# A transformer block with attention, state-space and mixture-of-experts branches

A Trainium2 kernel in Tile, and a series of changes to it. Each change is traced through the code, then its result is given.

The kernel runs 256 tokens of width 2048 through modulated normalisation, three mixing branches, a gated merge and a sixteen-expert feed-forward layer. Weights stream from HBM into rotating SBUF tiles; TensorE accumulates products in PSUM, and ScalarE and VectorE evacuate them. In the expert phase the generator `gather` builds each expert's token tile `X` from three BF16 parts in `h2`, while `unit` multiplies `X` by the streamed weights and calls `between()` to place jobs of the next expert among the matmuls. Tile derives every semaphore from the order in which the code writes and reads tiles, and `tc.issue_after` adds ordering edges on one engine. A final runtime loop serves experts that were sent more tokens than one tile of 64 holds.

## The inputs

The reference program's inputs, by name, type and shape:

~~~text
x: float32 [1, 256, 2048]
c: float32 [1, 2048]
w_ada: float32 [1, 2048, 12288]
b_ada: float32 [1, 12288]
g_norm_mix: float32 [1, 2048]
w_in: float32 [1, 2048, 11796]
b_fgate: float32 [1, 4]
g_q_fox: float32 [1, 128]
g_k_fox: float32 [1, 128]
conv_w: float32 [1, 4, 1536]
conv_b: float32 [1, 1536]
dt_bias: float32 [1, 16]
a_log: float32 [1, 16]
d_skip: float32 [1, 16]
g_ssm_norm: float32 [1, 1024]
w_branch_sb: float32 [1, 512, 2048]
w_branch_fox: float32 [1, 512, 2048]
w_branch_ssm: float32 [1, 1024, 2048]
w_out: float32 [1, 2048, 2048]
g_norm_ffn: float32 [1, 2048]
w_router: float32 [2048, 16]
b_router: float32 [16]
w_e_gate: float32 [1, 16, 2048, 1024]
w_e_up: float32 [1, 16, 2048, 1024]
w_e_down: float32 [1, 16, 1024, 2048]
~~~

## The kernel

This version passes the check below. Parts that the changes do not touch are left out, as marked.

~~~python
import math
from contextlib import ExitStack, contextmanager, nullcontext
import concourse.bass as bass
import concourse.tile as tile
from concourse import mybir
from concourse.masks import make_identity
from concourse._compat import with_exitstack
F32 = mybir.dt.float32
F32R = mybir.dt.float32r
BF16 = mybir.dt.bfloat16
U32 = mybir.dt.uint32
I32 = mybir.dt.int32
AF = mybir.ActivationFunctionType
ALU = mybir.AluOpType
AX = mybir.AxisListType
PSUM = bass.MemoryType.PSUM
DRAM = bass.MemoryType.DRAM
P = 128
D = 2048
KD = D // P
S = 256
NT = S // P
EPS = 1e-6
NH = 4
SSM_H = 16
SSM_I = 1024
CONV = 1536
NE = 16
FF = 1024
CAP = 64
C_SBQ, C_SBK, C_SBV = 0, 512, 1024
C_FXQ, C_FXK, C_FXV, C_FXF = 1536, 2048, 2560, 3072
C_Z, C_XBC, C_DT, C_GATE = 3076, 4100, 5636, 5652
SCALE = 128 ** -0.5
NEG = -1.0e30
ADA1 = 1.1
ADA2 = 0.85
NAT = 3
ROT2 = 12
GR = ((0, 4), (4, 8), (8, 16))
MODN = (2, 2, 4, 4, 4)
MODR = (1.0, 1.2)
NRAWC = 1
NRAW2 = 3
NM = 4
NRAWB = 1
NRAW = 6
# ... lines 48 to 54 left out
):
# ... lines 56 to 62 left out
    def open_pool(**kw):
        st = ctx.enter_context(ExitStack())
        return st, st.enter_context(tc.tile_pool(**kw))
    const = ctx.enter_context(tc.tile_pool(name="const", bufs=1, side="left"))
    wraw = ctx.enter_context(tc.tile_pool(name="wraw", bufs=NRAW, side="left"))
    wspl = ctx.enter_context(tc.tile_pool(name="wspl", bufs=3, side="left"))
# ... lines 69 to 71 left out
    ident = const.tile([P, P], F32)
    make_identity(nc, ident)
    ones = const.tile([P, P], F32)
    dve.memset(ones, 1.0)
    def tri(name, op, on, scale=1, width=P, dt=F32, pl=None, bufs=None):
        t = (pl or ui).tile([P, width], dt, name=name, bufs=bufs)
        pool.memset(t, on)
        pool.affine_select(out=t[:, 0:P], in_=t[:, 0:P], pattern=[[scale, P]], compare_op=op,
                           fill=0.0, base=0, channel_multiplier=-scale)
        return t
# ... lines 82 to 84 left out
    nones = ui.tile([P, P], F32)
    dve.memset(nones, -1.0)
    ogt = ui.tile([P, 2 * P], F32)
    dve.memset(ogt[:, 0:P], 1.0)
    dve.tensor_copy(ogt[:, P:2 * P], gt)
    negm = ui.tile([P, P], F32)
# ... lines 91 to 93 left out
    R_GS, R_CB, R_CW, R_GQ, R_GK = 32, 40, 52, 100, 101
    crow = pre.tile([KD, P], F32)
    sp.dma_start(out=crow, in_=c[0].rearrange("(k p) -> k p", p=P))
    rows = pre.tile([P, 2, P], F32)
# ... lines 98 to 106 left out
    colt = ui.tile([P, 2, P], F32)
    cols = colt[:, 0, :]
    def bcast_row(name, src, n):
        t = const.tile([P, n], F32, name=name)
        pool.dma_start(out=t, in_=src.rearrange("(o n) -> o n", o=1).to_broadcast([P, n]))
        return t
# ... lines 113 to 117 left out
    iota = const.tile([P, 2 * CAP], F32)
    pool.iota(iota.rearrange("p (a s) -> p a s", s=CAP), pattern=[[0, 2], [1, CAP]], base=1,
              channel_multiplier=0, allow_small_or_imprecise_dtypes=True)
    ecnt = const.tile([P, NE], F32)
    pool.iota(ecnt, pattern=[[-1, NE]], base=NE, channel_multiplier=0,
              allow_small_or_imprecise_dtypes=True)
    id2 = const.tile([P, P], F32)
    for i in range(2):
        dve.tensor_tensor(id2[:, i * CAP:(i + 1) * CAP], ident[:, 0:CAP], ident[:, CAP:P], op=ALU.add)
    modT = const.tile([P, 2, KD], F32)
    badT = colt[:, 1, 0:2 * KD].rearrange("p (v k) -> p v k", k=KD)
    g1T = colt[:, 1, 2 * KD:3 * KD]
    cs = const.tile([P, KD], F32)
    scl_m = const.tile([P, KD], F32)
    dram = ctx.enter_context(tc.tile_pool(name="dram", bufs=1, space=DRAM))
    sumd = dram.tile([4, D], F32)
    rowd = dram.tile([4, D], F32)
    lately = [None] * 3
    @contextmanager
    def behind_lately():
        with tc.issue_after(lately[0].ins), tc.issue_after(lately[1].ins), tc.issue_after(lately[2].ins):
            yield
    def split_w(raw, n=1024):
        ws = wspl.tile([P, 2, 1024], F32R, name="ws")
        h, l = ws[:, 0, :], ws[:, 1, :]
        lately[0] = act.copy(h[:, 0:n], raw)
        lately[1] = dve.tensor_tensor(l[:, 0:n], raw, h[:, 0:n].bitcast(F32), op=ALU.subtract)
        return h, l
    def split_to(h, l, src):
        act.copy(h, src)
        dve.tensor_tensor(l, src, h.bitcast(F32), op=ALU.subtract)
    def rsqrt(p, name, ms, n):
        v = p.tile([P, n], F32, name=name + "_v")
        rsqrt.first = dve.tensor_scalar(v, ms, EPS, None, op0=ALU.add)
        r = p.tile([P, n], F32, name=name + "_r")
        rsqrt.root = act.activation(r, v, AF.Sqrt)
        dve.reciprocal(r, r)
        u = p.tile([P, n], F32, name=name + "_u")
        dve.tensor_tensor(u, r, r, op=ALU.mult)
        dve.tensor_tensor(u, u, v, op=ALU.mult)
        dve.tensor_scalar(u, u, -0.5, 1.5, op0=ALU.mult, op1=ALU.add)
        dve.tensor_tensor(r, r, u, op=ALU.mult)
        return r
    rot = [[wraw] * NRAW, 0]
    RAWNAME = {wspl: "ws"}
    def rotate(pools):
        old, n = rot
        k = n % len(old)
        kept = [pl for pl in old[k:] + old[:k] if pl in pools]
        more = list(pools)
        for pl in kept:
            more.remove(pl)
        rot[:] = [kept + more, 0]
    def raw_tile(pl=None):
        if pl is None:
            pl = rot[0][rot[1] % len(rot[0])]
            rot[1] += 1
        t = pl.tile([P, 2048], F32, name=RAWNAME.get(pl, "wr"))
        return t
    def load_w(view, k0, nk, c0, cn, pl=None):
        t = raw_tile(pl)
        v = t[:, 0:nk * cn].rearrange("p (k n) -> p k n", n=cn)
        sp.dma_start(out=v, in_=view[:, k0:k0 + nk, c0:c0 + cn])
        return t
# ... lines 182 to 186 left out
    def mx():
        pl = mx_pools[nmx[0] % len(mx_pools)]
        nmx[0] += 1
        t = pl.tile([P, 512], F32, name="mx")
        return t
# ... lines 192 to 194 left out
    def cols_prep(i):
        ps = mx()
        pe.transpose(ps[:, 0:P], rows[:, i, :], ident)
        dve.tensor_copy(colt[:, i, :], ps[:, 0:P])
# ... lines 199 to 230 left out
    def ada_rest():
        for v in (2, 4, 3, 5):
            for q in range(2):
                ac = ad.tile([P, 1024], F32, name="acc_r", bufs=2)
# ... lines 235 to 244 left out
                for i in range(2):
                    red = ad.tile([P, 512], F32, name="red")
# ... lines 247 to 250 left out
            mr = ad.tile([KD, 3, P], F32, name="red")
# ... lines 252 to 261 left out
    def ada_need(*vs):
        while not ada_have.issuperset(vs):
            next(ada_step.gen, 0)
    class Every:
        def __init__(self, gen):
            self.gen, self.t = gen, 0.0
        def __call__(self, n):
            self.t += n
            while self.t >= 1 and next(self.gen, 0) != 0:
                self.t -= 1
    ada_step = Every(ada_rest())
    def mm_tok(ps, xH, xL, kx, wH, wL, first, last, ts=range(NT)):
        for t in ts:
            o = ps[t] if isinstance(ps, list) else ps[:, t, :]
            a, b = xH[:, kx, t * P:(t + 1) * P], xL[:, kx, t * P:(t + 1) * P]
            pe.matmul(o, lhsT=a, rhs=wH, start=first, stop=False)
            pe.matmul(o, lhsT=a, rhs=wL, start=False, stop=False)
            lately[2] = pe.matmul(o, lhsT=b, rhs=wH, start=False, stop=last)
    def mm_ch(ps, nb, xH, xL, kx, wH, wL, first, last):
        for b in range(nb):
            o = ps[:, b, :]
            a, l = wH[:, b * P:(b + 1) * P], wL[:, b * P:(b + 1) * P]
            pe.matmul(o, lhsT=a, rhs=xH[:, kx, :], start=first and b % 2 == 0, stop=False,
                      skip_group_check=True)
            pe.matmul(o, lhsT=a, rhs=xL[:, kx, :], start=False, stop=False, skip_group_check=True)
            pe.matmul(o, lhsT=l, rhs=xH[:, kx, :], start=False, stop=last, skip_group_check=True)
    def as_mode(ps, mode):
        return ps if mode == "tok" else ps.rearrange("p t (b s) -> p (t b) s", s=S)
    def mm_part(pv, mode, raw, k0, nk, xH, xL, kfirst, klast):
        for h0 in range(0, nk, 2):
            wH, wL = split_w(raw[:, h0 * 512:(h0 + 2) * 512])
            for j in range(2):
                k = k0 + h0 + j
                a, l = wH[:, j * 512:(j + 1) * 512], wL[:, j * 512:(j + 1) * 512]
                if mode == "tok":
                    mm_tok(pv, xH, xL, k, a, l, k == kfirst, k == klast)
                else:
                    mm_ch(pv, 4, xH, xL, k, a, l, k == kfirst, k == klast)
    def mm_full(pv, mode, raw, k0, nk, xT, kfirst, klast):
        for j in range(nk):
            k = k0 + j
            w = raw[:, j * 512:(j + 1) * 512]
            if mode == "tok":
                for t in range(NT):
                    pe.matmul(pv[:, t, :], lhsT=xT[:, k, t * P:(t + 1) * P], rhs=w, start=k == kfirst,
                              stop=k == klast)
            else:
                for b in range(4):
                    pe.matmul(pv[:, b, :], lhsT=w[:, b * P:(b + 1) * P], rhs=xT[:, k, :],
                              start=k == kfirst and b % 2 == 0, stop=k == klast, skip_group_check=True)
    def dn_tile(pl):
        t = pl.tile([P, 2, 512], F32, name="dn")
        return t
    def project(view, ks, c0, mode, xH, xL, ada):
        pv = as_mode(dn_tile(dn_pool), mode)
        for k0 in range(ks[0], ks[1], 4):
            nk = min(4, ks[1] - k0)
            raw = load_w(view, k0, nk, c0, 512)
            mm_part(pv, mode, raw, k0, nk, xH, xL, ks[0], ks[1] - 1)
            ada()
        return pv
    hH = h_pool.tile([P, KD, S], F32R)
    hL = h_pool.tile([P, KD, S], F32R)
# ... lines 325 to 327 left out
    U = ui.tile([P, 12, S + 4], F32)
    z = ui.tile([P, NT, SSM_I], F32)
    pool.memset(U[:, :, 0:4], 0.0)
    fqT = fi.tile([P, NH, S], F32)
    fkT = fi.tile([P, NH, S], F32)
    fv = fi.tile([P, NT, 512], F32)
    qT = si.tile([P, NH, S], F32)
    kT = si.tile([P, NH, S], F32)
    v = si.tile([P, NT, 512], F32)
# ... lines 337 to 340 left out
    yT = pre.tile([P, KD, S], F32)
    def evac(dst, pv, g):
        if g == 0:
            act.copy(dst, pv)
        else:
            dve.tensor_tensor(dst, pv, dst, op=ALU.add)
    def modulation():
        k0 = 0
        for n in MODN:
            acc = pre.tile([P, 2, n * P], F32, name="acc", bufs=2)
            yield from ada_cols(k0 * P, n * P, acc, araw if k0 else None,
                                {0: rx_first, 3: dg_last} if k0 == 0 else {})
            dve.scalar_tensor_tensor(scl_m[:, k0:k0 + n], modT[:, 1, k0:k0 + n], 1.0,
# ... lines 354 to 360 left out
    xt = [araw.tile([P, D], F32, name="wr") for _ in range(NT)]
    for t in range(NT):
        sp.dma_start(out=xt[t], in_=x_v[:, t, :])
    msx = pre.tile([P, NT], F32)
    with tc.issue_after(silu.ins):
        for t in range(NT):
            act.activation(yT[:, 8 * t:8 * t + 8, :].rearrange("p k s -> p (k s)"), xt[t],
                           AF.Square, scale=D ** -0.5, accum_out=msx[:, t:t + 1])
    rx = rsqrt(pre, "rx", msx, NT)
    rx_first = rsqrt.first
    dg = U[:, 11, 4:S + 4].rearrange("p (t s) -> p t s", s=P)
    for t in range(NT):
        dg_last = dve.tensor_scalar(dg[:, t, :], ident, rx[:, t:t + 1], None, op0=ALU.mult)
    for k2 in range(KD // 2):
        ps = mx()
        for j in range(2):
            for t in range(NT):
                pe.matmul(ps[:, j * S + t * P:j * S + (t + 1) * P],
                          lhsT=xt[t][:, (2 * k2 + j) * P:(2 * k2 + j + 1) * P], rhs=dg[:, t, :],
                          start=True, stop=True)
        act.copy(yT[:, 2 * k2:2 * k2 + 2, :], ps.rearrange("p (k s) -> p k s", s=S))
    made = [0]
    mods = modulation()
    def first_set(g):
# ... lines 385 to 387 left out
        while k0 < kb:
            while made[0] <= k0:
                next(mods, 0)
            n = min(4, min(made[0], kb) - k0)
            for pv, (c0, m, _) in zip(tiles, set_sb):
# ... lines 393 to 400 left out
    def other_set(g, st, ada):
        for c0, m, dst in st:
            evac(dst, project(w_in_v, GR[g], c0, m, hH, hL, ada), g)
    def proj(c0, mode, ada):
        return project(w_in_v, (0, KD), c0, mode, hH, hL, ada)
    mod_step = Every(mods)
    NG = len(GR)
    for g in range(NG - 1):
        first_set(g)
        for st in (set_fx, set_xbc, set_z):
            other_set(g, st, lambda: mod_step(MODR[g]))
    first_set(NG - 1)
    cols_prep(0)
# ... lines 414 to 420 left out
    def out_tiles(n, k):
        op, out_pool = open_pool(name="out" + n, bufs=1, side="right")
        outps.append(op)
        oH[n] = out_pool.tile([P, k, S], F32R, name="oH" + n)
        oL[n] = out_pool.tile([P, k, S], F32R, name="oL" + n)
    out_tiles("sb", 4)
    sbp, sb = open_pool(name="sbp", bufs=1, side="right")
    Z = sb.tile([P, NH, 384], F32)
    sp_ = sb.tile([P, NH, 384], F32)
    ls = sb.tile([P, NH, 384], F32)
# ... lines 431 to 440 left out
    def keep_past(t3):
        for c0 in (0, S):
            pool.affine_select(out=t3[:, :, c0:c0 + P], in_=t3[:, :, c0:c0 + P],
                               pattern=[[0, NH], [1, P]], compare_op=ALU.is_gt, fill=0.0,
                               base=0, channel_multiplier=-1)
# ... lines 446 to 454 left out
    def weighted_values(name, wT, vt):
        for h in range(NH):
            ps = mx()
            pe.matmul(ps[:, 0:S], lhsT=vt[:, 0, h * P:(h + 1) * P], rhs=wT[:, h, 0:S],
                      start=True, stop=False)
            pe.matmul(ps[:, P:S], lhsT=vt[:, 1, h * P:(h + 1) * P], rhs=wT[:, h, S:384],
                      start=False, stop=True)
            split_to(oH[name][:, h, :], oL[name][:, h, :], ps[:, 0:S])
    weighted_values("sb", ls, v)
    sbp.close()
    sip.close()
    other_set(NG - 1, set_fx, lambda: ada_step(ADA1))
    out_tiles("fx", 4)
    fxp, fx = open_pool(name="fxp", bufs=1, side="right")
# ... lines 469 to 479 left out
    smT = fx.tile([P, S], F32)
    act.copy(smT, ps_sm[:, 0:S])
    ps = mx()
    for t in range(NT):
        pe.transpose(ps[:, t * P:(t + 1) * P], smT[:, t * P:(t + 1) * P], ident)
    pst = ps[:, 0:S].rearrange("p (t n) -> p t n", n=P)
    sm = ui.tile([P, NT, 20], F32)
    smx = ui.tile([P, NT, 20], F32)
    smt = ui.tile([P, NT, 20], F32)
    smu = ui.tile([P, NT, 20], F32)
    dve.tensor_tensor(smx[:, :, 0:4], pst[:, :, 0:4],
                      fb_b.rearrange("p (o n) -> p o n", o=1).to_broadcast([P, NT, 4]), op=ALU.add)
    dve.tensor_scalar(smx[:, :, 0:4], smx[:, :, 0:4], -1.0, None, op0=ALU.mult)
    dve.tensor_tensor(smx[:, :, 4:20], pst[:, :, 4:20],
                      dtb_b.rearrange("p (o n) -> p o n", o=1).to_broadcast([P, NT, SSM_H]), op=ALU.add)
    sm_abs = act.activation(smt, smx, AF.Abs)
    act.activation(smt, smt, AF.Exp, scale=-1.0)
# ... lines 497 to 505 left out
    lf = ui.tile([P, NT, NH], F32)
    dve.tensor_scalar(lf, sm[:, :, 0:4], -1.0, None, op0=ALU.mult)
    dt_ = sm[:, :, 4:20]
    la = ui.tile([P, NT, SSM_H], F32)
    with tc.issue_after(sm_abs.ins):
        act.activation(alog_b, alog_b, AF.Exp)
    dve.scalar_tensor_tensor(la, dt_, -1.0,
                             alog_b.rearrange("p (o n) -> p o n", o=1).to_broadcast([P, NT, SSM_H]),
                             op0=ALU.mult, op1=ALU.mult)
    sq = fx.tile([P, NH, S], F32)
    gqs = const.tile([P, 1], F32)
    dve.tensor_scalar(gqs, cols[:, R_GQ:R_GQ + 1], SCALE, None, op0=ALU.mult)
    msq = fx.tile([P, 16], F32)
    for i, src in enumerate((fqT, fkT)):
        act.activation(sq, src, AF.Square, scale=P ** -0.5)
        for h2 in range(2):
            msp = mx()
            for j in range(4):
                pe.matmul(msp[:, j * P:(j + 1) * P],
                          lhsT=sq[:, 2 * h2 + j // 2, j % 2 * P:(j % 2 + 1) * P], rhs=ones, start=True,
                          stop=True)
            dve.tensor_copy(msq[:, i * 8 + h2 * 4:i * 8 + h2 * 4 + 4],
                            msp.rearrange("p (j s) -> p j s", s=P)[:, :, 0])
    rq = rsqrt(fx, "rq", msq, 16)
    for i, (src, g) in enumerate(((fqT, gqs), (fkT, cols[:, R_GK:R_GK + 1]))):
        for h2 in range(2):
            ps = mx()
            for j in range(4):
                n = i * 8 + h2 * 4 + j
                pe.matmul(ps[:, j * P:(j + 1) * P], lhsT=rq[:, n:n + 1].to_broadcast([P, P]), rhs=ident,
                          start=True, stop=True)
            sv = src[:, 2 * h2:2 * h2 + 2, :].rearrange("p h s -> p (h s)")
            dve.scalar_tensor_tensor(sv, sv, g, ps, op0=ALU.mult, op1=ALU.mult)
    pT = fx.tile([P, NH, 384], F32)
    fst = fx.tile([P, NH, NT, 3], F32)
    rg0 = fx.tile([P, NH, P], F32)
    rg1 = fx.tile([P, NH, S], F32)
# ... lines 543 to 545 left out
    for h in range(NH):
        pr = fx.tile([P, 384], F32, name="pr", bufs=2)
# ... lines 548 to 553 left out
        pe.matmul(ps[:, P:384], lhsT=le, rhs=rg1[:, h, :], start=False, stop=False)
        pe.matmul(ps[:, P:S], lhsT=ones, rhs=rg0[:, h, :], start=False, stop=False)
        pe.matmul(ps[:, S:384], lhsT=ident, rhs=negm, start=False, stop=True)
        for t, (a, b) in enumerate(((0, P), (P, 384))):
            m = fst[:, h, t, 0:1]
            dve.tensor_reduce(m, ps[:, a:b], axis=AX.X, op=ALU.max, negate=True)
            act.activation(pr[:, a:b], ps[:, a:b], AF.Exp, bias=m, accum_out=fst[:, h, t, 1:2])
            dve.reciprocal(fst[:, h, t, 2:3], fst[:, h, t, 1:2])
            dve.tensor_scalar(pr[:, a:b], pr[:, a:b], fst[:, h, t, 2:3], None, op0=ALU.mult)
        ps2 = mx()
        for a in range(3):
            pe.transpose(ps2[:, a * P:(a + 1) * P], pr[:, a * P:(a + 1) * P], ident)
        act.copy(pT[:, h, :], ps2[:, 0:384])
    weighted_values("fx", pT, fv)
    fxp.close()
    fip.close()
    other_set(NG - 1, set_xbc, lambda: ada_step(ADA1))
    out_tiles("ss", 8)
    smp, ss = open_pool(name="smp", bufs=1, side="right")
    for b in range(12):
        o = ss.tile([P, S], F32, name="cv", bufs=2)
# ... lines 575 to 581 left out
    xs = ss.tile([P, NT, SSM_I], F32)
    xdt = ss.tile([P, NT, SSM_I], F32)
    for t in range(NT):
        for b4 in range(2):
# ... lines 586 to 590 left out
            for dst, by in ((xdt, dt_[:, t, hl]), (xs, dsk_b[:, hl])):
                dve.tensor_tensor(dst[:, t, cl].rearrange("p (h q) -> p h q", q=64),
                                  ps.rearrange("p (h q) -> p h q", q=64),
                                  by.rearrange("p (h o) -> p h o", o=1).to_broadcast([P, 8, 64]), op=ALU.mult)
    cbm = ss.tile([P, 2, 384], F32)
    for g in range(2):
# ... lines 597 to 599 left out
        pe.matmul(ps[:, S:384], lhsT=Bt[:, P:S], rhs=Ct[:, P:S], start=True, stop=True)
        act.copy(cbm[:, g, :], ps[:, 0:384])
    for c0 in (0, S):
        pool.affine_select(out=cbm[:, :, c0:c0 + P], in_=cbm[:, :, c0:c0 + P],
                           pattern=[[0, 2], [1, P]], compare_op=ALU.is_ge, fill=0.0, base=0,
                           channel_multiplier=-1)
    other_set(NG - 1, set_z, lambda: ada_step(ADA1))
    act.activation(z, z, AF.Silu)
    for h8 in range(2):
        yp = [mx() for _ in range(NT)]
        for hh in range(8):
            h = h8 * 8 + hh
            R = ss.tile([P, 384], F32, name="R", bufs=2)
# ... lines 613 to 615 left out
            pe.matmul(ps[:, 0:S], lhsT=gt, rhs=R[:, 0:S], start=True, stop=False)
            pe.matmul(ps[:, P:S], lhsT=ones, rhs=R[:, S:384], start=False, stop=True)
            pe.matmul(ps[:, S:384], lhsT=gt, rhs=R[:, S:384], start=True, stop=True)
            M = ss.tile([P, 384], F32, name="M", bufs=3)
# ... lines 620 to 630 left out
    msy = ss.tile([P, NT], F32)
# ... lines 632 to 655 left out
    def m_tile(shape, dt):
        t = mt_pool.tile(shape, dt, name="m")
        return t
# ... lines 659 to 661 left out
    for n in range(4):
        merged = mg.tile([P, NT, 512], F32)
        for i, (name, wb, kb) in enumerate(branches):
            ps = proj(C_GATE + i * D + n * 512, "tok", lambda: ada_step(ADA2))
            sg = mg.tile([P, NT, 512], F32, name="sg")
            act.activation(sg, ps, AF.Sigmoid)
            ps = project(wb[0].rearrange("(k p) n -> p k n", p=P), (0, kb), n * 512, "tok",
                         oH[name], oL[name], lambda: ada_step(ADA2))
            if i == 0:
                dve.tensor_tensor(merged, ps, sg, op=ALU.mult)
# ... lines 672 to 699 left out
    x2 = x2_pool.tile([P, NT, D], F32)
    h2p, h2_pool = open_pool(name="h2p", bufs=1, side="right")
    h2 = [h2_pool.tile([P, NT, D], BF16, name=f"h2{i}") for i in range(3)]
    fnp, fn = open_pool(name="fnp", bufs=2, side="right")
    r2 = constb.tile([P, NT], F32, name="r2c")
    ident_b = constb.tile([P, P], BF16)
    pool.tensor_copy(ident_b, ident)
    shT = constb.tile([P, KD], F32)
    def row_bcast(dst, v, c0, c1):
        pool.dma_start(out=dst, in_=rowd[v:v + 1, c0:c1].to_broadcast([P, c1 - c0]))
    pool.dma_start(out=shT.rearrange("p (k j) -> p k j", j=2), in_=rowd[1].rearrange("(k p j) -> p k j", p=P, j=2))
    shsc = fn.tile([P, 2, KD], F32, bufs=1)
    wr = fn.tile([P, KD, NE], F32, bufs=1)
    act.dma_start(out=wr, in_=w_router.rearrange("(k p) e -> p k e", p=P))
    def router_prep():
        mr = fn.tile([KD, 2, P], F32, name="prep", bufs=1)
# ... lines 716 to 721 left out
        dve.tensor_tensor(wrA, wr,
                          shsc[:, 1, :].rearrange("p (k o) -> p k o", o=1).to_broadcast([P, KD, NE]),
                          op=ALU.mult)
        ps = mx()
# ... lines 726 to 728 left out
        col = fn.tile([NE, P], F32, name="prep", bufs=1)
        dve.tensor_copy(col, ps[0:NE, 0:1].to_broadcast([NE, P]))
        ps = mx()
        pe.transpose(ps[:, 0:NE], col, ident[0:NE, 0:NE])
        dve.tensor_copy(shr, ps[:, 0:NE])
    wrA = fn.tile([P, KD, NE], F32, bufs=1)
    shr = fn.tile([P, NE], F32, bufs=1)
# ... lines 736 to 739 left out
    def load_e(view, j=2):
        t = raw_tile()
        sp.dma_start(out=t.rearrange("p (j n) -> p j n", j=j), in_=view)
        return t
    w_out_v = w_out[0].rearrange("(k p) n -> p k n", p=P)
    mss = fn.tile([P, NT, 4], F32, bufs=1)
    le_b = tri("le_b", ALU.is_ge, 1.0, width=2 * P, dt=BF16, pl=fn, bufs=1)
    warm = fn.tile([P, 1], F32, bufs=1)
    dve.memset(warm, 1.0)
    lgp = mx()
    for n in range(4):
        c0, c1 = n * 512, (n + 1) * 512
        gch = fn.tile([P, 2, 512], F32, bufs=1)
# ... lines 753 to 775 left out
        if n == 0:
            with behind_lately():
                router_prep()
        if n == 3:
            act.activation(warm, warm, AF.Sqrt)
        def h2_first(t):
            vc = fn.tile([P, 512], F32, name="vc", bufs=2)
            dve.tensor_tensor(vc, x2[:, t, c0:c1], gch[:, 1, :], op=ALU.mult)
            act.copy(h2[0][:, t, c0:c1], vc)
            return vc
        def h2_rest(t, vc):
            dve.tensor_tensor(vc, vc, h2[0][:, t, c0:c1], op=ALU.subtract)
            act.copy(h2[1][:, t, c0:c1], vc)
            dve.tensor_tensor(h2[2][:, t, c0:c1], vc, h2[1][:, t, c0:c1], op=ALU.subtract)
        if n == 3:
            late_parts = []
        for t in range(NT):
            x2T = fn.tile([P, 4, P], F32, bufs=1)
            xc = x2[:, t, c0:c1]
            tmp = fn.tile([P, 512], F32, name="tmp", bufs=2)
# ... lines 796 to 800 left out
            act.activation(tmp, xc, AF.Square, scale=D ** -0.5, accum_out=mss[:, t, n:n + 1])
            cp = dve.tensor_copy if n == 3 and t == 1 else act.copy
            cp(x2T, pst.rearrange("p (k s) -> p k s", s=P))
            for b in range(4):
# ... lines 805 to 807 left out
        for t in range(NT):
            vc = h2_first(t)
            if n < 3:
                h2_rest(t, vc)
            else:
                late_parts.append(vc)
    ms2 = fn.tile([P, NT], F32)
    dve.tensor_reduce(ms2, mss, axis=AX.X, op=ALU.add)
    dve.tensor_copy(r2, rsqrt(fn, "r2", ms2, NT))
    with tc.issue_after(rsqrt.root.ins):
        act.activation(warm, warm, AF.Sigmoid)
    def b3(a, n):
        return a.rearrange("p (o n) -> p o n", o=1).to_broadcast([P, NT, n])
    def small(name, *shape, dt=F32, pl=fn):
        t = pl.tile([P] + list(shape), dt, name=name, bufs=1)
        return t
    lgs = fn.tile([NE, S], F32, name="tmp", bufs=2)
# ... lines 825 to 830 left out
    for t in range(NT):
        dve.scalar_tensor_tensor(aff[:, t, :], lg[:, t, :], r2[:, t:t + 1], shr, op0=ALU.mult,
                                 op1=ALU.add)
    sigm = act.activation(aff, aff, AF.Sigmoid)
    sel = small("sel", NT, NE)
    dve.tensor_tensor(sel, aff, b3(brt_b, NE), op=ALU.add)
# ... lines 837 to 843 left out
    def per_t(fn_):
        for t in range(NT):
            i = fn_(t)
        return i
    m4, o4 = small("m4", NT, 2), small("o4", NT, 4)
    dve.tensor_reduce(m4[:, :, 0], gs, axis=AX.X, op=ALU.max)
    per_t(lambda t: dve.scalar_tensor_tensor(o4[:, t, :], gs[:, t, :], m4[:, t, 0:1], ecnt[:, 0:4],
                                             op0=ALU.is_equal, op1=ALU.mult))
    dve.tensor_reduce(m4[:, :, 1], o4, axis=AX.X, op=ALU.max)
    per_t(lambda t: dve.tensor_scalar(o4[:, t, :], o4[:, t, :], m4[:, t, 1:2], NEG, op0=ALU.is_lt,
                                      op1=ALU.mult))
    sel4 = sel.rearrange("p t (g i) -> p (t g) i", i=4)
    dve.tensor_tensor(sel4, sel4,
                      o4.rearrange("p t (g o) -> p (t g) o", o=1).to_broadcast([P, NT * 4, 4]),
                      op=ALU.add)
    m8, sc, sd = small("m8", NT, 8), small("sc", NT, NE), small("sd", NT, NE)
    asg = small("asg", NT, NE, dt=BF16)
    per_t(lambda t: dve.max(out=m8[:, t, :], in_=sel[:, t, :]))
    per_t(lambda t: dve.tensor_scalar(sc[:, t, :], sel[:, t, :], m8[:, t, 1:2], 2.0 * NE, op0=ALU.is_gt,
                                      op1=ALU.mult))
    per_t(lambda t: dve.scalar_tensor_tensor(sd[:, t, :], sel[:, t, :], m8[:, t, 1:2], ecnt,
                                             op0=ALU.is_ge, op1=ALU.mult))
    dve.tensor_tensor(sc, sc, sd, op=ALU.add)
    per_t(lambda t: dve.max(out=m8[:, t, :], in_=sc[:, t, :]))
    chosen = per_t(lambda t: dve.tensor_scalar(asg[:, t, :], sc[:, t, :], m8[:, t, 1:2], None,
                                               op0=ALU.is_ge))
    rkp = mx()
# ... lines 871 to 877 left out
    def one_hot(rke):
        O = constb.tile([P, NT, 2 * CAP], BF16, name="O")
        dve.tensor_tensor(O, iota.rearrange("p (o s) -> p o s", o=1).to_broadcast([P, NT, 2 * CAP]),
                          rke.to_broadcast([P, NT, 2 * CAP]), op=ALU.is_equal)
        return O
    def slot_scale(rke):
        Or = constb.tile([P, NT, CAP], F32, name="Or")
        for t in range(NT):
            slot_scale.last = dve.tensor_scalar(Or[:, t, :], iota[:, 0:CAP], rke[:, t, :], r2[:, t:t + 1],
                                                op0=ALU.is_equal, op1=ALU.mult)
        return Or
    O0, Or0 = one_hot(rank[:, :, 0:1]), slot_scale(rank[:, :, 0:1])
    cmb = small("cmb", NT, NE, pl=constb)
    dve.tensor_tensor(cmb, asg, aff, op=ALU.mult)
    wsum = small("wsum", NT)
    dve.tensor_reduce(wsum, cmb, axis=AX.X, op=ALU.add)
    dve.reciprocal(wsum, wsum)
    dve.tensor_tensor(cmb, cmb, wsum.rearrange("p (t o) -> p t o", o=1).to_broadcast([P, NT, NE]),
                      op=ALU.mult)
    cnp = mx()
    for t in range(NT):
        pe.matmul(cnp[:, 0:NE], lhsT=le_b[:, P:2 * P], rhs=asg[:, t, :], start=t == 0, stop=t == NT - 1)
    cn = small("cn", NE)
    xr_f = small("xr_f", NE + 1)
    dve.tensor_copy(cn, cnp[:, 0:NE])
    dve.tensor_scalar(xr_f[:, 0:NE], cn, float(CAP), None, op0=ALU.is_gt)
    for q in (2, 3):
        dve.scalar_tensor_tensor(xr_f[:, 0:NE], cn, float(q * CAP), xr_f[:, 0:NE], op0=ALU.is_gt,
                                 op1=ALU.add)
    dve.tensor_reduce(xr_f[:, NE:NE + 1], xr_f[:, 0:NE], axis=AX.X, op=ALU.max)
    xr_i = small("xr_i", NE + 1, dt=I32, pl=constb)
    dve.tensor_copy(xr_i, xr_f)
    fnp.close()
    mxbp.close()
    dn.close()
    ringp, ring_pool = open_pool(name="ring", bufs=3, space=PSUM)
    def mx2():
        t = mx_pool.tile([P, 512], F32, name="mx")
        return t
    moep, moe = open_pool(name="moep", bufs=2, side="right")
    def ring():
        t = ring_pool.tile([P, 2, 512], F32, name="ring")
        return t
    def gather(O, Or, X, kg=8):
        for g in range(KD // kg):
            ps = mx2()
            for kk in range(kg):
                k2, j = divmod(g * kg + kk, 2)
                o = ps[:, kk * CAP:(kk + 1) * CAP]
                i = 0
                for t in range(NT):
                    for part in h2:
                        pe.matmul(o, lhsT=part[:, t, k2 * 256 + j:(k2 + 1) * 256:2], rhs=O[:, t, 0:CAP],
                                  start=i == 0, stop=i == 5)
                        i += 1
            if g == 0:
                pr = mx2()
                for t in range(NT):
                    pe.matmul(pr[:, 0:CAP], lhsT=ones, rhs=Or[:, t, :], start=t == 0, stop=t == NT - 1)
                rB = moe.tile([P, 1, CAP], F32, name="rB", bufs=1)
                act.copy(rB[:, 0, :], pr[:, 0:CAP])
            ks = slice(g * kg, (g + 1) * kg)
            dve.tensor_tensor(X[:, ks, :], ps[:, 0:kg * CAP].rearrange("p (k s) -> p k s", s=CAP),
                              rB.to_broadcast([P, kg, CAP]), op=ALU.mult)
            dve.tensor_tensor(
                X[:, ks, :], X[:, ks, :],
                shT[:, ks].rearrange("p (k o) -> p k o", o=1).to_broadcast([P, kg, CAP]), op=ALU.add)
            yield
    def x_tile():
        X = moe.tile([P, KD, CAP], F32, name="X", bufs=2)
        return X
    def scatter(O):
        ps = mx2()
        for t in range(NT):
            pe.matmul(ps[:, t * P:(t + 1) * P], lhsT=O[:, t, :], rhs=ident_b, start=True, stop=True)
        OT = moe.tile([P, S], F32R, name="OT", bufs=3)
        act.copy(OT, ps[:, 0:S])
        return OT
    soon, todo = [], []
    def between():
        for jobs in (soon, todo):
            if jobs:
                return jobs.pop(0)()
    def pair(acc, cc, lhs, k, rhs, last):
        for j in range(2):
            pe.matmul(acc[j * CAP:(j + 1) * CAP, cc, :], lhsT=lhs[:, k + j, :], rhs=rhs[j],
                      start=k == 0, stop=k == last)
    def drain():
        while soon:
            between()
    def unit(lhs, view, nk2):
        acc = ring()
        for k2 in range(nk2):
            raw = load_e(view(k2))
            for cc in range(2):
                pair(acc, cc, lhs, 2 * k2, [raw[:, j * 1024 + cc * 512:j * 1024 + (cc + 1) * 512]
                                            for j in range(2)], 2 * nk2 - 2)
            between()
        return acc
    def hidden(acc):
        raw = moe.tile([P, 1024], F32, name="graw", bufs=1)
        act.copy(raw, acc.rearrange("p a b -> p (a b)"))
        def rest():
            ps = mx2()
            for b in range(8):
                pe.matmul(ps[:, b * CAP:(b + 1) * CAP], lhsT=raw[:, b * P:(b + 1) * P], rhs=id2[:, 0:CAP],
                          start=True, stop=True)
            return ps.rearrange("p (k s) -> p k s", s=CAP)
        return rest
    def gate_unit(wg, X):
        rest = hidden(unit(X, lambda k2: wg[:, k2], 8))
        sg = moe.tile([P, 8, CAP], F32, name="sgt", bufs=1)
        soon.insert(0, lambda: act.activation(sg, rest(), AF.Silu))
        return sg
    def up_unit(wu, X, sg):
        rest = hidden(unit(X, lambda k2: wu[:, k2], 8))
        A = moe.tile([P, 8, CAP], F32, name="A", bufs=1)
        soon.insert(0, lambda: dve.tensor_tensor(A, rest(), sg, op=ALU.mult))
        return A
    def flush():
        while soon or todo:
            between()
    def down_unit(wd, A):
        ys = []
        for hf in range(2):
            acc = unit(A, lambda k2: wd[:, k2, :, hf * 1024:(hf + 1) * 1024], 4)
            y = moe.tile([P, 1024], F32, name="graw", bufs=1)
            dve.tensor_tensor(y, acc.rearrange("p a b -> p (a b)"), late[0][:, hf * 1024:(hf + 1) * 1024],
                              op=ALU.mult)
            yp = late[1].tile([P, 2, 1024], F32R, name="y", bufs=2)
            split_to(yp[:, 0, :], yp[:, 1, :], y)
            ys.append(yp)
        return ys
    def combine_part(OT, cme, parts, n, t):
        cl = slice(n * 512, (n + 1) * 512)
        ps = mx2()
        for i, y in enumerate(parts):
            pe.matmul(ps, lhsT=OT[:, t * P:(t + 1) * P], rhs=y, start=i == 0, stop=i == len(parts) - 1)
        dve.scalar_tensor_tensor(x2[:, t, cl], ps, cme[:, t, :], x2[:, t, cl], op0=ALU.mult, op1=ALU.add)
    def combine(OT, cme, ys):
        for n in range(4):
            parts = [ys[n // 2][:, i, n % 2 * 512:(n % 2 + 1) * 512] for i in range(2)]
            for t in range(NT):
                todo.append(lambda n=n, t=t, parts=parts: combine_part(OT, cme, parts, n, t))
    state = {}
    def prepare(e, kg=8):
        rke = rank[:, :, e:e + 1]
        X = x_tile()
        state[e] = [X, None]
        O, Or = (one_hot(rke), slot_scale(rke)) if e else (O0, Or0)
        parts = gather(O, Or, X, kg)
        def weights():
            state[e][1] = scatter(O)
        return [lambda: next(parts, 0)] * (KD // kg) + [weights]
    jobs = prepare(0, 4)
    jobs[0]()
    jobs[1]()
    h2_rest(0, late_parts[0])
    with tc.issue_after(slot_scale.last.ins), tc.issue_after(sigm.ins):
        h2_rest(1, late_parts[1])
    soon += jobs[2:]
    sg = gate_unit(wg_v[0], state[0][0])
    for e in range(NE - 1):
        soon += prepare(e + 1)
        A = up_unit(wu_v[e], state[e][0], sg)
        if e == 0:
            rotate([pl for pl in rot[0] if pl is not wraw2])
            wr2p.close()
            latep, lt = open_pool(name="latep", bufs=1, side="left")
            late.append(lt.tile([P, D], F32, name="gfB"))
            late.append(lt)
            row_bcast(late[0], 3, 0, D)
        sg = gate_unit(wg_v[e + 1], state[e + 1][0])
        assert len(soon) == 1
        combine(state[e][1], cmb[:, :, e:e + 1], down_unit(wd_v[e], A))
    A, OT = up_unit(wu_v[NE - 1], state[NE - 1][0], sg), state[NE - 1][1]
    while todo:
        todo.pop(0)()
    flush()
    OT, cme = OT.bitcast(F32), cmb[:, :, NE - 1:NE]
    y_last = late[1].tile([P, D], F32, name="y", bufs=2)
    wl_v = w_e_down[0, NE - 1].rearrange("(b p) n -> p b n", p=P)
    def give_out(n):
        cl = slice(n * 512, (n + 1) * 512)
        for t in range(NT):
            combine_part(OT, cme, [y_last[:, cl]], n, t)
            act.dma_start(out=out_v[:, t, cl], in_=x2[:, t, cl])
    for n in range(4):
        cl = slice(n * 512, (n + 1) * 512)
        acc = ring()
        for b0 in (0, 4):
            raw = load_e(wl_v[:, b0:b0 + 4, cl], 4)
            for b in (0, 2):
                pair(acc, 0, A, b0 + b, [raw[:, (b + j) * 512:(b + j + 1) * 512] for j in range(2)], 6)
            if n and b0 == 0:
                give_out(n - 1)
        dve.tensor_tensor(y_last[:, cl], acc[:, 0, :], late[0][:, cl], op=ALU.mult)
    give_out(3)
    with tc.If(nc.values_load(xr_i[0:1, NE:NE + 1], min_val=0, max_val=3) > 0):
        with tc.For_i(0, NE) as ev:
            nr = nc.values_load(xr_i[0:1, bass.ds(ev, 1)], min_val=0, max_val=3)
            rke = moe.tile([P, NT, 1], F32, bufs=1)
            cme = moe.tile([P, NT, 1], F32, bufs=1)
            dve.tensor_copy(rke, rank[:, :, bass.ds(ev, 1)])
            dve.tensor_copy(cme, cmb[:, :, bass.ds(ev, 1)])
            with tc.For_i(0, nr):
                dve.tensor_scalar(rke, rke, -float(CAP), None, op0=ALU.add)
                O, X = one_hot(rke), x_tile()
                OT = scatter(O)
                list(gather(O, slot_scale(rke), X))
                sg = gate_unit(wg_v[bass.ds(ev, 1)][0], X)
                flush()
                A = up_unit(wu_v[bass.ds(ev, 1)][0], X, sg)
# ... lines 1091 to 1094 left out
_INS = ["x", "c", "w_ada", "b_ada", "g_norm_mix", "w_in", "b_fgate", "g_q_fox", "g_k_fox", "conv_w",
# ... lines 1096 to 1098 left out
def kernel(**inputs):
# ... lines 1100 to 1105 left out
    for name in _INS:
        a = _np.ascontiguousarray(inputs[name])
        arrays[f"in_{name}_dram"] = a
        args.append(nc.dram_tensor(f"in_{name}_dram", a.shape, mybir.dt.from_np(a.dtype),
                                   kind="ExternalInput").ap())
    args.append(nc.dram_tensor("out_0_dram", (1, S, D), F32, kind="ExternalOutput").ap())
    with _tile.TileContext(nc) as tc:
        kernel_body(tc, *args)
    r = _run(nc, [arrays], core_ids=[0])
    return r.results[0]["out_0_dram"]
~~~

## The check

Each version is built for the chip and then run in the instruction-level simulator with its race detector on. The run must end, and the outputs must be finite and agree with the reference within bounds. A version can fail by a data race (a PSUM bank conflict among them), a semaphore race, a deadlock, NaN or inf, wrong values, a read of memory that it has not written, or a refusal by the build. The simulator fills memory that was never written with NaN and refuses most reads of bytes that still belong to an earlier tile. Tile gives a tile its slot at its first write; tiles of one tag take their slots in the order in which the code first writes them, while other ready work may be reordered; a deadlock over slots is found when the kernel is built.

## Change 1, to the kernel above

~~~diff
--- before.py
+++ after.py
@@ -1028,14 +1028,14 @@
         parts = gather(O, Or, X, kg)
         def weights():
             state[e][1] = scatter(O)
-        return [lambda: next(parts, 0)] * (KD // kg) + [weights]
+        return [lambda: next(parts, 0)] * (KD // kg + 1) + [weights]
     jobs = prepare(0, 4)
-    jobs[0]()
-    jobs[1]()
-    h2_rest(0, late_parts[0])
+    for job in jobs[0:3]:
+        job()
     with tc.issue_after(slot_scale.last.ins), tc.issue_after(sigm.ins):
-        h2_rest(1, late_parts[1])
-    soon += jobs[2:]
+        for t in range(NT):
+            h2_rest(t, late_parts[t])
+    soon += [jobs[3], jobs[4], jobs[5]]
     sg = gate_unit(wg_v[0], state[0][0])
     for e in range(NE - 1):
         soon += prepare(e + 1)
~~~

The change makes `prepare` return one more `next(parts, 0)` job, runs the first three jobs before both `h2_rest` calls, puts both calls under the two `tc.issue_after` edges, and queues the remaining three. Two things are to be checked: whether the three early parts read only `h2` columns already written, and whether the longer `soon` list drains before `gate_unit` reads the next `X` and `assert len(soon) == 1` is reached.

With `kg` 4, group g reads `h2` columns 512g to 512g + 511. The first three jobs run groups 0 to 2, columns 0 to 1535, which `h2_first` and `h2_rest` wrote in passes n = 0, 1 and 2. Group 3 reads 1536 to 2047, the columns of both `late_parts` calls, and it is `jobs[3]`, traced after them. `slot_scale.last` and `sigm` were traced before `moe` was opened, so the edges make `h2_rest` wait for no `moe` tile. The early reads are of written columns only.

`jobs[4]` resumes past the last `yield`, ends the generator and gets the default 0. In the first gate unit `between()` pops group 3 after k2 = 0, and k2 = 6 is the first step to read `X[:, 12]`. Later calls of `prepare` return 2 + 1 + 1 = 4 jobs, five entries with the Silu at e = 0. `up_unit` calls `between()` eight times, which drains them, and then inserts one job. `gate_unit` finds `X` complete, pops that job and inserts its Silu, so one entry stands at `assert len(soon) == 1`.

Verdict: it passes the check.

Result: the version passed the check.

## Change 2, on top of change 1

~~~diff
--- before.py
+++ after.py
@@ -919,7 +919,13 @@
         t = ring_pool.tile([P, 2, 512], F32, name="ring")
         return t
     def gather(O, Or, X, kg=8):
+        ps = mx2()
+        for t in range(NT):
+            pe.matmul(ps[:, 0:CAP], lhsT=ones, rhs=Or[:, t, :], start=t == 0, stop=t == NT - 1)
+        rB = moe.tile([P, 1, CAP], F32, name="rB", bufs=1)
+        act.copy(rB[:, 0, :], ps[:, 0:CAP])
         for g in range(KD // kg):
+            yield
             ps = mx2()
             for kk in range(kg):
                 k2, j = divmod(g * kg + kk, 2)
@@ -930,19 +936,12 @@
                         pe.matmul(o, lhsT=part[:, t, k2 * 256 + j:(k2 + 1) * 256:2], rhs=O[:, t, 0:CAP],
                                   start=i == 0, stop=i == 5)
                         i += 1
-            if g == 0:
-                pr = mx2()
-                for t in range(NT):
-                    pe.matmul(pr[:, 0:CAP], lhsT=ones, rhs=Or[:, t, :], start=t == 0, stop=t == NT - 1)
-                rB = moe.tile([P, 1, CAP], F32, name="rB", bufs=1)
-                act.copy(rB[:, 0, :], pr[:, 0:CAP])
             ks = slice(g * kg, (g + 1) * kg)
             dve.tensor_tensor(X[:, ks, :], ps[:, 0:kg * CAP].rearrange("p (k s) -> p k s", s=CAP),
                               rB.to_broadcast([P, kg, CAP]), op=ALU.mult)
-            dve.tensor_tensor(
-                X[:, ks, :], X[:, ks, :],
-                shT[:, ks].rearrange("p (k o) -> p k o", o=1).to_broadcast([P, kg, CAP]), op=ALU.add)
-            yield
+            dve.tensor_tensor(X[:, ks, :], X[:, ks, :],
+                              shT[:, ks].rearrange("p (k o) -> p k o", o=1).to_broadcast([P, kg, CAP]),
+                              op=ALU.add)
     def x_tile():
         X = moe.tile([P, KD, CAP], F32, name="X", bufs=2)
         return X
~~~

The change moves the `rB` computation out of the `g == 0` branch into an opening step of `gather`, and moves the `yield` from the end of each group to its start. Two things are to be checked: whether the `next` calls that `prepare` makes run the last group before `X` is read, and whether the one-slot `rB` keeps its values until every group of its `gather` has read them.

`prepare` returns `KD // kg + 1` calls of `next`. For `kg` 4 the first runs the opening step up to the `yield` of g = 0, and the other four run groups 0 to 3; the last one leaves the loop and gets the default 0. `jobs[0:3]` writes `X[:, 0:8]`. Groups 2 and 3 are popped after k2 = 0 and k2 = 1 of the first gate unit, where k2 = 4 is the first step to read `X[:, 8]`. For `kg` 8 the three calls run the opening step and both groups, and the eight `between()` calls of `up_unit` drain them before `gate_unit` reads the next `X`. Every group runs in time.

`rB` has `bufs=1`; one opening step writes it and all groups of that generator read it. Expert 0's last group is traced in the first gate unit, ahead of `prepare(e + 1)`, and each later generator is drained within one `up_unit`, or by `list` in the runtime loop. The next `rB` is thus first written after those reads and waits for their release, so the values last.

Verdict: it passes the check.

Result: the version passed the check.

## Change 3, on top of change 2

~~~diff
--- before.py
+++ after.py
@@ -936,6 +936,12 @@
                         pe.matmul(o, lhsT=part[:, t, k2 * 256 + j:(k2 + 1) * 256:2], rhs=O[:, t, 0:CAP],
                                   start=i == 0, stop=i == 5)
                         i += 1
+            if g == 0:
+                pr = mx2()
+                for t in range(NT):
+                    pe.matmul(pr[:, 0:CAP], lhsT=ones, rhs=Or[:, t, :], start=t == 0, stop=t == NT - 1)
+                rB = moe.tile([P, 1, CAP], F32, name="rB", bufs=1)
+                act.copy(rB[:, 0, :], pr[:, 0:CAP])
             ks = slice(g * kg, (g + 1) * kg)
             dve.tensor_tensor(X[:, ks, :], ps[:, 0:kg * CAP].rearrange("p (k s) -> p k s", s=CAP),
                               rB.to_broadcast([P, kg, CAP]), op=ALU.mult)
~~~

The change puts a second computation of `rB` back into the `g == 0` branch of `gather`, while the opening step that also computes it remains. Two things are to be checked: whether the second `rB` can take the only slot of its tag with every later read naming that tile, and whether `pr` can get an `mx` slot while the group's `ps` still holds one.

The opening step writes a first `rB` with `act.copy` and yields. Group 0 then binds a new tile of the same `bufs=1` tag before any line reads the old one. The first tile's only accessor is its own copy, traced earlier and waiting for nothing in group 0, so its slot comes free for the second. From there on the name is not bound again, and every group's `rB.to_broadcast([P, kg, CAP])` reads the second tile. It holds the same product of `ones` and `Or`, so the values are unchanged.

At `pr = mx2()` the group's `ps` is still live, since the multiply that reads it stands below. The `mx` tile of the opening step is read only by the copy into the first `rB`, so it frees its slot without group 0. Two tiles then have to be live, `ps` and `pr`, the same pair that group 0 of the printed kernel holds. `pr` is freed by its copy and `ps` by the multiply, and neither needs a third `mx` tile.

Verdict: it passes the check.

Result: the version passed the check.

## Change 4, to the kernel above

~~~diff
--- before.py
+++ after.py
@@ -919,7 +919,13 @@
         t = ring_pool.tile([P, 2, 512], F32, name="ring")
         return t
     def gather(O, Or, X, kg=8):
+        ps = mx2()
+        for t in range(NT):
+            pe.matmul(ps[:, 0:CAP], lhsT=ones, rhs=Or[:, t, :], start=t == 0, stop=t == NT - 1)
+        rB = moe.tile([P, 1, CAP], F32, name="rB", bufs=1)
+        act.copy(rB[:, 0, :], ps[:, 0:CAP])
         for g in range(KD // kg):
+            yield
             ps = mx2()
             for kk in range(kg):
                 k2, j = divmod(g * kg + kk, 2)
@@ -939,10 +945,9 @@
             ks = slice(g * kg, (g + 1) * kg)
             dve.tensor_tensor(X[:, ks, :], ps[:, 0:kg * CAP].rearrange("p (k s) -> p k s", s=CAP),
                               rB.to_broadcast([P, kg, CAP]), op=ALU.mult)
-            dve.tensor_tensor(
-                X[:, ks, :], X[:, ks, :],
-                shT[:, ks].rearrange("p (k o) -> p k o", o=1).to_broadcast([P, kg, CAP]), op=ALU.add)
-            yield
+            dve.tensor_tensor(X[:, ks, :], X[:, ks, :],
+                              shT[:, ks].rearrange("p (k o) -> p k o", o=1).to_broadcast([P, kg, CAP]),
+                              op=ALU.add)
     def x_tile():
         X = moe.tile([P, KD, CAP], F32, name="X", bufs=2)
         return X
~~~

The change adds an opening step to `gather` that fills `rB`, moves the `yield` from the end of each group to its start, and keeps the `g == 0` fill and `prepare` as they were. Two things are to be checked: whether two `rB` tiles per `gather` can share one slot, and whether the jobs from `prepare` resume `gather` often enough to write all of `X`.

Each `gather` makes two `rB` tiles under one tag with `bufs=1`. The first is written by the `act.copy` of the opening step and read by nothing, because the `g == 0` branch binds the name to the second before `rB.to_broadcast` is reached. Once the first copy is done its slot is free, so the two tiles share it safely.

The `yield` now stands ahead of each group's work, so n groups need n + 1 resumes. For `kg` 4 `prepare` makes `KD // kg` = 4 calls: the opening step, then groups 0, 1 and 2. Group 3, which alone writes `X[:, 12:16]`, is never traced.

In `gate_unit(wg_v[0], state[0][0])` groups 1 and 2 are popped after k2 = 0 and k2 = 1, in time for k2 = 2 to 5. At k2 = 6 `pair` reads `lhs[:, 12, :]`, which lies in bytes that `moe` took over from `fn` and that no write of this `X` covered. Later experts lose group 1 of two as well, but expert 0's gate unit comes a whole `up_unit` earlier.

Verdict: it reads memory that it has not written, or goes out of bounds.

Result: the version read memory that it had not written, or went out of bounds.

~~~text
RuntimeError: Attempt to read data for sbuf tensor X_6437 (id: 696) accessed memory that's potentially conflicting with
  - gch_6173 (line 752, id: 654)
~~~

## Change 5, to the kernel above

~~~diff
--- before.py
+++ after.py
@@ -939,7 +939,7 @@
             ks = slice(g * kg, (g + 1) * kg)
             dve.tensor_tensor(X[:, ks, :], ps[:, 0:kg * CAP].rearrange("p (k s) -> p k s", s=CAP),
                               rB.to_broadcast([P, kg, CAP]), op=ALU.mult)
-            dve.tensor_tensor(
+            gather.last = dve.tensor_tensor(
                 X[:, ks, :], X[:, ks, :],
                 shT[:, ks].rearrange("p (k o) -> p k o", o=1).to_broadcast([P, kg, CAP]), op=ALU.add)
             yield
@@ -1031,10 +1031,11 @@
         return [lambda: next(parts, 0)] * (KD // kg) + [weights]
     jobs = prepare(0, 4)
     jobs[0]()
+    first = gather.last
     jobs[1]()
-    h2_rest(0, late_parts[0])
-    with tc.issue_after(slot_scale.last.ins), tc.issue_after(sigm.ins):
-        h2_rest(1, late_parts[1])
+    with tc.issue_after(first.ins), tc.issue_after(sigm.ins):
+        for t in range(NT):
+            h2_rest(t, late_parts[t])
     soon += jobs[2:]
     sg = gate_unit(wg_v[0], state[0][0])
     for e in range(NE - 1):
~~~

The change records each group's final vector instruction as `gather.last` and issues both `h2_rest` calls behind the first group's one and `sigm`, in place of the second call alone behind `slot_scale.last` and `sigm`. Two things are to be checked: whether the first group's writes of `X` and `rB` need no bytes that the `late_parts` tiles hold until `h2_rest`, and whether the last group reads `h2` only after `h2_rest` writes it.

`fn` and `moe` are both opened with `side="right"`, and `fnp.close()` stands before `moe` is opened, so `moe` lies over the bytes of `fn`. `late_parts` holds two `vc` tiles of `fn`, both slots of `bufs=2`, whose last accessors are the vector subtracts of `h2_rest`.

Under `tc.issue_after(first.ins)` those subtracts queue behind `first`, group 0's add into `X`. The add follows the multiply, the multiply reads `rB`, and `rB` is written by `act.copy(rB[:, 0, :], pr[:, 0:CAP])`. That copy is the first write of a `moe` tile, and `moe` lies over bytes that the `vc` tiles still hold, so it waits for the subtracts, which wait for `first`, which waits for the copy. Group 0's `ps` and `pr` keep their `mx` slots, `O0` stays in use, and with no `X` the weight tiles of `unit` are never freed for `load_e`.

Group 3 reads columns 1536 to 2047 as `jobs[3]`, traced after both `h2_rest` calls, so that order is right. It cannot be reached, because the circle stops the schedule at build.

Verdict: it deadlocks.

Result: the version deadlocked.

~~~text
DeadlockException: Deadlock detected!
Tile wr_6823 (needed by I-6824, InstDMACopy from kernel.py::742) is waiting for a slot of tag 'wr' (without tag= or offset=, a tile's tag is its name) of pool 'wraw' (bufs=6); all of that tag's slots are held by wr_6570, wr_6581, wr_6587, wr_6593, wr_6599, wr_6605.
Tile wr_6863 (needed by I-6864, InstDMACopy from kernel.py::742) is waiting for a slot of tag 'wr' (without tag= or offset=, a tile's tag is its name) of pool 'wrawb' (bufs=1); all of that tag's slots are held by wr_6621.
Tile O_6615 (needed by I-6616, InstTensorTensor from kernel.py::880) is waiting for a slot of tag 'O' (without tag= or offset=, a tile's tag is its name) of pool 'constb' (bufs=1); all of that tag's slots are held by O_6405.
[cut]
~~~
